# A change to a kernel

A Trainium2 kernel in raw Bass. Each change is traced through the code before it is run; then its result is given, and at the end why.

## The inputs

From the reference program:

~~~python
D_MODEL = 1024
BATCH = 1
SEQ = 512
DEPTH = 2
N_BRANCHES = 4
BRANCH_WIDTH = D_MODEL // 4
HEAD_DIM = 64
N_HEADS = BRANCH_WIDTH // HEAD_DIM
HGRN_CHUNK = 64
IDX_HEADS = 8
IDX_DIM = 32
TOPK_MAX = 256
Q_BLOCK = 128
ROPE_THETA = 10000.0
RWKV_W_LORA = 32
RWKV_A_LORA = 32
RWKV_V_LORA = 32
RWKV_G_LORA = 64
RWKV_COLS = 3 * BRANCH_WIDTH + RWKV_W_LORA + RWKV_A_LORA + RWKV_G_LORA
D_FF = 4 * D_MODEL
NORM_EPS = 1e-6
RWKV_GN_EPS = 64e-5
MASK_VALUE = -1e30
COL_SIZES = (
    BRANCH_WIDTH, BRANCH_WIDTH, BRANCH_WIDTH, BRANCH_WIDTH,
    BRANCH_WIDTH, BRANCH_WIDTH, BRANCH_WIDTH,
    IDX_HEADS * IDX_DIM, IDX_DIM, IDX_HEADS,
    RWKV_COLS,
    BRANCH_WIDTH, BRANCH_WIDTH, BRANCH_WIDTH, N_HEADS,
    N_BRANCHES * D_MODEL,
)
IN_COLS = sum(COL_SIZES)
kernel_name = 'hybrid_gated_hgrn2_dsa_rwkv7_fox'
F32 = jnp.float32
_drawn_inputs = setup_inputs
def setup_inputs(seed: int = 0) -> dict:
    key = jax.random.key(seed)
    ks = jax.random.split(key, 32)
    W = BRANCH_WIDTH
    def nrm(k, shape, scale):
        return scale * jax.random.normal(k, shape, F32)
    def gain(k, n):
        return 1.0 + nrm(k, (DEPTH, n), 0.02)
    return {
        'x': nrm(ks[0], (BATCH, SEQ, D_MODEL), 1.0),
        'norm_mix_pre': gain(ks[1], D_MODEL),
        'norm_mix_post': gain(ks[2], D_MODEL),
        'norm_mlp_pre': gain(ks[3], D_MODEL),
        'norm_mlp_post': gain(ks[4], D_MODEL),
        'w_in': nrm(ks[5], (DEPTH, D_MODEL, IN_COLS), D_MODEL ** -0.5),
        'w_branch': nrm(ks[6], (DEPTH, N_BRANCHES, W, D_MODEL), W ** -0.5),
        'w_out': nrm(ks[7], (DEPTH, D_MODEL, D_MODEL), D_MODEL ** -0.5),
        'hgrn_lb_logits': nrm(ks[8], (DEPTH, W), 1.0),
        'hgrn_norm_w': gain(ks[9], HEAD_DIM),
        'fox_f_bias': 2.0 + nrm(ks[10], (DEPTH, N_HEADS), 0.5),
        'rwkv_mu': jax.random.uniform(ks[11], (DEPTH, RWKV_COLS), F32),
        'rwkv_w0': -3.0 + nrm(ks[12], (DEPTH, W), 1.0),
        'rwkv_w2': nrm(ks[13], (DEPTH, RWKV_W_LORA, W), 0.5 * RWKV_W_LORA ** -0.5),
        'rwkv_a0': nrm(ks[14], (DEPTH, W), 0.5),
        'rwkv_a2': nrm(ks[15], (DEPTH, RWKV_A_LORA, W), RWKV_A_LORA ** -0.5),
        'rwkv_g2': nrm(ks[16], (DEPTH, RWKV_G_LORA, W), RWKV_G_LORA ** -0.5),
        'rwkv_k_k': 0.85 + nrm(ks[17], (DEPTH, W), 0.05),
        'rwkv_k_a': 1.0 + nrm(ks[18], (DEPTH, W), 0.05),
        'rwkv_r_k': nrm(ks[19], (DEPTH, N_HEADS, HEAD_DIM), 0.1),
        'rwkv_ln_w': gain(ks[20], W),
        'rwkv_ln_b': nrm(ks[21], (DEPTH, W), 0.02),
        'rwkv_v0': nrm(ks[22], (DEPTH - 1, W), 0.5),
        'rwkv_v1': nrm(ks[23], (DEPTH - 1, W, RWKV_V_LORA), W ** -0.5),
        'rwkv_v2': nrm(ks[24], (DEPTH - 1, RWKV_V_LORA, W), RWKV_V_LORA ** -0.5),
        'w_up': nrm(ks[25], (DEPTH, D_MODEL, D_FF), D_MODEL ** -0.5),
        'w_down': nrm(ks[26], (DEPTH, D_FF, D_MODEL), D_FF ** -0.5),
    }
def setup_inputs(seed=0):
    import zlib
    import numpy as np
    out = dict(_drawn_inputs(seed))
    spreads = {}
    factors = {'norm_mlp_pre': 2.72,
     'norm_mlp_post': 2.907,
     'hgrn_norm_w': 13.517,
     'rwkv_ln_w': 19.107,
     'rwkv_ln_b': 18.539,
     'norm_mix_post': 2.749,
     'fox_f_bias': 5.521,
     'rwkv_r_k': 4.058}
    for name, (base, spread) in spreads.items():
        noise = np.random.default_rng([zlib.crc32(name.encode()), seed]).standard_normal(out[name].shape)
        drawn = base * np.exp(spread * noise) if base else spread * noise
        out[name] = jnp.asarray(drawn.astype(out[name].dtype))
    for name, factor in factors.items():
        out[name] = (out[name] * factor).astype(out[name].dtype)
    return out
~~~

## The kernel

This version passes the check below. Parts that the changes do not touch are left out, as marked.

~~~python
import numpy as np
import concourse.bass as bass
from concourse import mybir
from contextlib import ExitStack
LAYERS, T, D = 2, 512, 1024
P = 128
KT = D // P
W = D // 4
HD = 64
H = W // HD
NT = T // P
FT = W // P
IH, IDIM, TOPK = 8, 32, min(256, T // 4)
DFF = 4 * D
QUARTERS = 4
EPS, GN_EPS = 1e-6, 64e-5
NEG = -8e30
TAKEN = -3e38
CH = KT * P
CHM = CH + FT * P
A_Q, A_F, A_I, A_G = 0, 256, 512, 768
B_Q, B_K, B_V, B_IQ, B_IK, B_IW = 1024, 1280, 1536, 1792, 2048, 2080
C_R, C_K, C_V, C_L = 2088, 2344, 2600, 2856
D_Q, D_K, D_V, D_F, GATE = 2984, 3240, 3496, 3752, 3756
SM_IK, SM_F, SM_IW = 0, 32, 64
PROJ_A = (("aq", "fm", 2), ("af", "fm", 2), ("ai", "tm", 2), ("ag", "fm", 2))
PROJ_B = (("bs", "fm", 1), ("bq", "fm", 2), ("bk", "fm", 2), ("biq", "fm", 2), ("bv", "tm", 2))
PROJ_C = (("cr", "fm", 2), ("ck", "fm", 2), ("cv", "fm", 2), ("cl", "fm", 1))
PROJ_D = (("dq", "fm", 2), ("dk", "fm", 2), ("dv", "tm", 2))
DENSE = []
# ... lines 31 to 37 left out
MLP0 = len(DENSE)
BANK0 = -MLP0 % 4
INDEX = {(n, i): k for k, (n, i, _, _) in enumerate(DENSE)}
TAKEN_BY = {e: [sum(x[3] == e for x in DENSE[:k + 1]) for k in range(MLP0)] for e in ("act", "dve")}
ACT0, DVE0 = TAKEN_BY["act"][-1], TAKEN_BY["dve"][-1]
CHUNK_OF = [sum(not x[0].startswith("branch") for x in DENSE[:k + 1]) - 1 for k in range(MLP0)]
LAST_OF_CHUNK = {c: k for k, c in enumerate(CHUNK_OF)}
MLP_CHUNK0 = CHUNK_OF[-1] + 1
CHUNKS = MLP_CHUNK0 + 16 * QUARTERS
NA, NB, NC, ND = (sum(n for _, _, n in x) for x in (PROJ_A, PROJ_B, PROJ_C, PROJ_D))
RUNS = (("proj", 0, 0, NA + NB + NC), ("merge", 0, NA + NB + NC, 2 * KT), ("proj", NA + NB + NC, NA + NB + NC + 2 * KT, ND),
# ... lines 49 to 56 left out
    at = 0
    def place(key, steps, limit):
        nonlocal at
        at = max(at, min(at + steps, END[INDEX[limit]]))
        reach[key], taken[key], gated[key] = at, at - TAKE_LAG, at - GATE_LAG
    def all_of(key, last):
        nonlocal at
        end = END[INDEX[last]]
        at = max(at, end)
        reach[key], taken[key], gated[key] = at, max(end, at - TAKE_LAG), max(end, at - GATE_LAG)
# ... lines 67 to 106 left out
TAKE_LAG, GATE_LAG = 4, 8
FILL = {"a_level": (8, 8, 8, 8, 8, 8, 8, 8), "a_keys": 2, "a_chunk": 2, "a_norm": 4, "b_rope": 2, "b_ix": 1, "b_topk": 5,
        "b_att": (1, 1), "c_start": 8, "c_prep": (4, 4, 4, 20), "c_mask": 3, "c_level": (1, 1), "c_out": (2, 2, 2), "c_norm": 4,
        "d_prep": 20, "d_att": (0, 0)}
REACH, TAKEN_TO, GATED_TO = schedule()
# ... lines 112 to 117 left out
NPAR = _n
PAR = NPAR + 256 + 64 + 256
# ... lines 120 to 124 left out
NCON = _n
LEVELS = [2 ** i for i in range(7)]
def constants():
# ... lines 128 to 133 left out
    def rot(dim):
        half, r = dim // 2, j % dim
        return np.where((r < half) & (i == j + half), -1.0, 0.0) + np.where((r >= half) & (i == j - half), 1.0, 0.0)
# ... lines 137 to 156 left out
    for k, dim in enumerate((HD, IDIM)):
        inv = (1.0 / (np.float32(10000.0) ** (np.arange(0, dim, 2, dtype=np.float32) / np.float32(dim)))).astype(np.float32)
        ang = np.arange(T, dtype=np.float32)[None, :] * inv[:, None]
        rope[:, 2 * k] = np.tile(np.cos(ang), (2 * P // dim, 1))
        rope[:, 2 * k + 1] = np.tile(np.sin(ang), (2 * P // dim, 1))
    return c, m.reshape(P, -1), rope.reshape(P, -1)
class Signal:
    def __init__(self, handle, name, per_layer):
        self.handle, self.name, self.per_layer, self.count = handle, name, per_layer, 0
    def at(self, layer, k):
        return self.handle, layer * self.per_layer + k
    def up(self, times=1):
        self.count += times
        return self.handle, 1
def trunk_kernel(nc, x_in, wproj, wmerge, wrest, par_in, con_in, mask_in, rope_in, out):
    f32, f32r, u8 = mybir.dt.float32, mybir.dt.float32r, mybir.dt.uint8
    ALU, ACT, AX = mybir.AluOpType, mybir.ActivationFunctionType, mybir.AxisListType
    nc.disable_value_cache = True
    MUL, ADD, SUB = ALU.mult, ALU.add, ALU.subtract
    ctx = ExitStack()
    with ctx:
        def sb(name, shape, dt=f32):
            return ctx.enter_context(nc.sbuf_tensor(name, shape, dt))
        signals = []
        def signal(name, per_layer):
            signals.append(Signal(ctx.enter_context(nc.semaphore(name)), name, per_layer))
            return signals[-1]
        x = sb("x", [P, KT, T])
        hn = [sb(f"hn_{n}", [P, KT, T], f32r) for n in ("hi", "lo")]
        y = [sb(f"y_{n}", [P, 2, FT, T], f32r) for n in ("hi", "lo")]
        wsl = sb("wsl", [P, 2, CHM])
        wsp = [sb(f"w_{n}", [P, 2, CHM], f32r) for n in ("hi", "lo")]
# ... lines 189 to 198 left out
        tmp = sb("tmp", [P, 4, T])
        rstd = sb("rstd", [P, T])
# ... lines 201 to 206 left out
        ps = [ctx.enter_context(nc.psum_tensor(f"bank{i}", [P, 512], f32)) for i in range(8)]
        def S(i, half=None):
            v = slab[:, i, :].rearrange("p (t n) -> p t n", t=FT)
            return v if half is None else v[:, half, :]
        def C(name, lo=0, hi=P, n=P):
            return con[lo:hi, CC[name]:CC[name] + n]
        def pcol(name, i=0, lo=0, hi=P):
            return par[lo:hi, PC[name] + i:PC[name] + i + 1]
        def heads(ap):
            return ap.rearrange("p (h t) -> p h t", h=H)
        def over_heads(ap):
            return ap[:, None, :].to_broadcast([P, H, P])
        def halves(ap, n, half):
            return ap.rearrange("p (b two n) -> p b two n", two=2, n=n)[:, :, half, :]
        def packed(ap, n):
            return ap.rearrange("p (b n) -> p b n", n=n)
        def level_half(side, k, n, half):
            m = (side * len(LEVELS) + k) * P
            v = halves(msk[:, m:m + P], n, half)
            return v[:, None, :, :].to_broadcast([P, H, P // (2 * n), n])
        def level(side, k):
            m = (side * len(LEVELS) + k) * P
            return over_heads(msk[:, m:m + P])
        def half(i):
            return slab[:, i // 2, (i % 2) * T:(i % 2 + 1) * T]
# ... lines 232 to 236 left out
        once = ctx.enter_context(nc.semaphore("tables_loaded"))
        x_loaded = ctx.enter_context(nc.semaphore("x_loaded"))
        masks_ready = ctx.enter_context(nc.semaphore("masks_ready"))
        cleared = ctx.enter_context(nc.semaphore("buffers_cleared"))
        carrier = ctx.enter_context(nc.semaphore("wait_carrier"))
        stored = ctx.enter_context(nc.semaphore("out_stored"))
        rope_in_ = signal("rope_loaded", 16)
        w_arrived = [ctx.enter_context(nc.semaphore(f"weights_arrived_{s}")) for s in range(2)]
# ... lines 245 to 247 left out
        dense_done = signal("dense_done", MLP0 + 16 * QUARTERS)
        w_hi_done = signal("weights_hi_ready", CHUNKS)
        w_split = signal("weights_split", CHUNKS)
        act_took = signal("act_took_dense", ACT0 + 8 * QUARTERS)
# ... lines 252 to 256 left out
        SUMMED = (KT, KT + 1, 2 * KT + 1, 2 * KT + 2)
        added = signal("squares_added", 2 * (KT - 1))
        rstd_done = signal("rstd_by_exp", 4)
        h_raw = signal("h_ready", 2 * KT)
        h_hi = signal("h_hi_ready", 2 * KT)
        h_ready = signal("h_split", 2 * KT)
        a_prep = signal("a_gate_logit_ready", 1)
        a_ln = signal("a_log_gate_ready", 1)
        a_diff = signal("a_decay_exponents_ready", 8)
# ... lines 266 to 347 left out
        u_ready = signal("hidden_ready", 4 + 8 * QUARTERS)
        block = ctx.enter_context(nc.Block())
        ONCE = 16 * 2
        @block.sync
        def _(sp):
            sp.dma_start(con[:, :], con_in).then_inc(once, 16)
            NM = 2 * len(LEVELS) * P
            sp.dma_start(slab[:, 0:2, :].rearrange("p a n -> p (a n)")[:, 0:NM], mask_in).then_inc(once, 16)
            sp.dma_start(x[:, :, :].rearrange("p k t -> p (k t)"), x_in).then_inc(x_loaded, 16)
            with sp.Fori(0, LAYERS) as layer:
                for name, at, first, count in RUNS:
                    src, size, per_layer = {"proj": (wproj, CH, NA + NB + NC + ND), "merge": (wmerge, CHM, 4 * KT),
                                            "rest": (wrest, CH, KT + 16 * QUARTERS)}[name]
                    with sp.Fori(0, count // 2) as pair:
                        for s in range(2):
                            row = sp.snap(layer * per_layer + 2 * pair + (at + s))
                            need = sp.snap(layer * CHUNKS + 2 * pair + (first + s + 1))
                            sp.wait_ge(w_split.handle, need)
                            sp.dma_start(wsl[:, s, 0:size],
                                         src[bass.ds(row, 1)].rearrange("a p n -> (a p) n")).then_inc(w_arrived[s], 16)
            sp.wait_ge(x_tiles.handle, LAYERS * 2 * KT + X0)
            sp.dma_start(out, x[:, :, :].rearrange("p k t -> p (k t)")).then_inc(stored, 16)
            sp.wait_ge(stored, 16)
        @block.tensor
        def _(pe):
# ... lines 373 to 375 left out
            with pe.Fori(0, LAYERS) as L:
                step = [0]
                def product3(o_, stat, mov, first, last):
                    mm(o_, stat[0], mov[0], start=first, stop=False)
                    mm(o_, stat[0], mov[1], start=False, stop=False)
                    return mm(o_, stat[1], mov[0], start=False, stop=last)
                def weights(c, off, k):
                    w0 = off + k * P
                    return [w[:, c % 2, w0:w0 + P] for w in wsp]
                def begin(d):
                    name, i, _, _ = DENSE[d]
                    n = int(name[-1]) if name.startswith("branch") else None
                    if n is None:
                        pe.wait_ge(*w_split.at(L, CHUNK_OF[d] + 3))
                    elif i == 0:
                        pe.wait_ge(*(y_ready.at(L, n // 2 + 1) if n % 2 == 0 else at_o.at(L, (n // 2 + 1) * NT)))
                    if d >= 4:
                        taker = DENSE[d - 4][3]
                        pe.wait_ge(*{"act": act_took, "dve": dve_took}[taker].at(L, TAKEN_BY[taker][d - 4]))
                def dense(place_):
                    for s_ in range(step[0], REACH[place_]):
# ... lines 397 to 399 left out
                        if k == 0:
                            begin(d)
                        if d == 0:
                            pe.wait_ge(*h_ready.at(L, k + 1))
                        if name == "out" and i == 0:
                            pe.wait_ge(*m_split.at(L, k + 1))
                        o_ = ps[(BANK0 + d) % 4]
# ... lines 407 to 417 left out
                        if s_ + 1 == END[d]:
                            ins.then_inc(*dense_done.up())
                    step[0] = REACH[place_]
                def norm_sum(j, m):
                    pe.wait_ge(*squared.at(L, j * KT + m + 1))
                    mm(ps[4][:, :], C("ones"), tmp[:, m % 2, :], start=m == 0, stop=m == KT - 1).then_inc(*sumsq.up())
                def norm_total(j):
                    pe.wait_ge(*added.at(L, (j + 1) // 2 * (KT - 1)))
                    mm(ps[4][:, :], C("ones"), rstd[:, :], start=True, stop=True).then_inc(*sumsq.up())
                def norm_sums(j):
                    for m in range(KT):
                        norm_sum(j, m)
                def attention(which, q, k, v, pt):
                    base = 16 * which
                    def logits(i):
                        b, h = divmod(i, H)
                        lo = (h % 2) * HD
                        n = (b + 1) * P
                        if i >= 2:
                            pe.wait_ge(*at_mx.at(L, base + i - 1))
                        last = which == 0
                        ins = mm(ps[4 + i % 2][:, 0:n], q[lo:lo + HD, h // 2, b * P:(b + 1) * P],
                                 k[lo:lo + HD, h // 2, 0:n], start=True, stop=last)
                        if not last:
                            ins = mm(ps[4 + i % 2][:, b * P:n], C("ident"), C("cneg"), start=False, stop=True)
                        ins.then_inc(*at_lg.up())
                    def outputs(i):
                        b, h = divmod(i, H)
                        pe.wait_ge(*at_pt.at(L, base + i + 1))
                        if h == 0 and (b >= 2 or which):
                            pe.wait_ge(*at_o.at(L, which * NT + b - 1))
                        lo, o0 = (h % 2) * HD, b % 2 * 256 + h // 2 * P
                        for j in range(b + 1):
                            ins = mm(ps[7][lo:lo + HD, o0:o0 + P], v[:, j, h * HD:(h + 1) * HD],
                                     S(pt + i % 4 // 2, i % 2)[:, j * P:(j + 1) * P], start=j == 0, stop=j == b)
                        if h == H - 1:
                            ins.then_inc(*at_pv.up())
                    logits(0)
                    logits(1)
                    for i in range(16):
                        if i + 2 < 16:
                            logits(i + 2)
                        dense(("bd"[which] + "_att", i, 0))
                        pe.wait_ge(*at_p.at(L, base + i + 1))
                        if i:
                            pe.wait_ge(*at_pt.at(L, base + i))
                        for j in range(i // H + 1):
                            ins = pe.transpose(ps[6][:, j * P:(j + 1) * P], S(6 + i % 4 // 2, i % 2)[:, j * P:(j + 1) * P],
                                               C("ident"))
                        ins.then_inc(*at_tr.up())
                        if i:
                            outputs(i - 1)
                        dense(("bd"[which] + "_att", i, 1))
                    outputs(15)
# ... lines 472 to 504 left out
                AT = [slab[:, 16 + c // 2, (c % 2) * T:(c % 2 + 1) * T] for c in range(NT)]
# ... lines 506 to 604 left out
                RT, AA, KK, BB = S(6), S(7), S(8), S(5)
                tm = [slab[:, i, :].rearrange("p (c n) -> p c n", c=NT) for i in (1, 2, 4)]
                LTm, MTm, RBm, RKm, X_, XT_, R_, *PPs = c_halves
                for c in range(NT):
# ... lines 609 to 625 left out
                    for lv in range(1, 7):
# ... lines 627 to 635 left out
                        PP = PPs[lv % 2]
# ... lines 637 to 663 left out
                    U_ = R_[:, 256:512]
# ... lines 665 to 701 left out
                pe.wait_ge(*d_bcu.at(L, H))
                pe.wait_ge(*act_took.at(L, TAKEN_BY["act"][INDEX[("dv", 1)]]))
                attention(1, S(10), S(11), slab[:, 12, :].rearrange("p (c n) -> p c n", c=NT), 8)
                dense("rest")
# ... lines 706 to 708 left out
                with pe.Fori(0, QUARTERS) as q:
                    for j in range(16):
                        up = j < 8
                        pe.wait_ge(*w_split.at(L, q * 16 + (MLP_CHUNK0 + j + 3)))
                        if j < 4:
                            pe.wait_ge(*dve_took.at(L, q * 8 + (DVE0 - 8 + j + 5)))
                        elif j < 12:
                            pe.wait_ge(*act_took.at(L, q * 8 + (ACT0 + j - 3)))
                        else:
                            pe.wait_ge(*dve_took.at(L, q * 8 + (DVE0 + j - 11)))
                        for k in range(KT):
                            if j == 0:
                                pe.wait_ge(*h_ready.at(L, KT + k + 1))
                            if j == 8:
                                pe.wait_ge(*u_ready.at(L, q * 8 + (4 + k + 1)))
                            ins = product3(ps[j % 4][:, :], weights(j, 0, k), [v[:, k, :] for v in (hn if up else u)],
                                           k == 0, k == KT - 1)
                        ins.then_inc(*dense_done.up(QUARTERS))
                norm_total(3)
        @block.scalar
        def _(act):
            fn = act.activation
            def link(ins, sig=act_step):
                ins.then_inc(*sig.up())
                act.wait_ge(*sig.at(L, sig.count))
            act.wait_ge(once, ONCE)
            act.wait_ge(x_loaded, 16)
            act.wait_ge(cleared, 1)
            with act.Fori(0, LAYERS) as L:
                def hi_part(c):
                    act.wait_ge(w_arrived[c % 2], L * (8 * CHUNKS) + 16 * (c // 2 + 1))
                    if c >= 2:
                        act.wait_ge(*dense_done.at(L, LAST_OF_CHUNK[c - 2] + 1))
                    size = CHM if DENSE[LAST_OF_CHUNK[c]][0].startswith("branch") else CH
                    fn(wsp[0][:, c % 2, 0:size], wsl[:, c % 2, 0:size], ACT.Copy).then_inc(*w_hi_done.up())
                def copy(o_, scale=1.0):
                    return lambda b_: fn(o_, b_, ACT.Copy, scale=scale)
                def tokens(slab_i, i):
                    return lambda b_: fn(slab[:, slab_i, :].rearrange("p (c n) -> p c n", c=NT)[:, :, i * P:(i + 1) * P],
                                         b_.rearrange("p (c n) -> p c n", c=NT), ACT.Copy)
                def forget(i):
                    def go(b_):
                        fn(S(2, i), b_, ACT.Sigmoid)
                        return fn(S(1, i), b_, ACT.Sigmoid, scale=-1.0)
                    return go
                def out_gate(i):
                    def go(b_):
                        fn(S(3, i), b_, ACT.Copy)
                        return fn(S(19, i), b_, ACT.Sigmoid)
                    return go
# ... lines 759 to 765 left out
                def take(place_):
                    while place[0] < MLP0:
                        d = place[0]
                        name, i, _, _ = DENSE[d]
                        gate = name.startswith("gate")
                        if END[d + gate] > TAKEN_TO[place_]:
                            break
                        act.wait_ge(*dense_done.at(L, d + 1))
                        b_ = ps[(BANK0 + d) % 4][:, :]
                        if gate:
                            g_ = TAKEN_BY["dve"][d + 1]
                            if g_ > 2:
                                act.wait_ge(*product.at(L, g_ - 2))
                            ins = fn(tmp[:, g_ % 2, :], b_, ACT.Sigmoid)
                        elif name == "out":
                            if i >= 3:
                                act.wait_ge(*added.at(L, i - 2))
                            elif i:
                                act.wait_ge(*product.at(L, 4 * KT))
                            fn(tmp[:, i % 2, :] if i else rstd[:, :], b_, ACT.Square).then_inc(*squared.up())
                            ins = fn(mix[:, i, :], b_, ACT.Copy)
                        else:
                            ins = to_sbuf[name](i)(b_)
                        ins.then_inc(*act_took.up())
                        if gate:
                            act.wait_ge(*dense_done.at(L, d + 2))
                        if CHUNK_OF[d] + 2 < MLP_CHUNK0:
                            hi_part(CHUNK_OF[d] + 2)
                        place[0] = d + 1 + gate
                def norm_hi(j):
                    for m in range(KT):
                        act.wait_ge(*h_raw.at(L, j * KT + m + 1))
                        fn(hn[0][:, m, :], tmp[:, 2 + m % 2, :], ACT.Copy).then_inc(*h_hi.up())
                        if j == 0 and m == 2:
                            hi_part(1)
                def norm_rstd(j):
                    act.wait_ge(*sumsq.at(L, SUMMED[j]))
                    link(fn(rstd[:, :], ps[4][:, :], ACT.Ln, scale=1.0 / D, bias=C("eps", n=1)))
                    fn(rstd[:, :], rstd[:, :], ACT.Exp, scale=-0.5).then_inc(*rstd_done.up())
                def attention(which, pt):
                    base = 16 * which
                    def transposed(i):
                        b = i // H
                        act.wait_ge(*at_tr.at(L, base + i + 1))
                        fn(S(pt + i % 4 // 2, i % 2)[:, 0:(b + 1) * P], ps[6][:, 0:(b + 1) * P], ACT.Copy)\
                            .then_inc(*at_pt.up())
                        take(("bd"[which] + "_att", i, 1))
                    for i in range(16):
                        b, h = divmod(i, H)
                        n = (b + 1) * P
                        buf = S(6 + i % 4 // 2, i % 2)
                        act.wait_ge(*at_mx.at(L, base + i + 1))
                        fn(buf[:, 0:n], buf[:, 0:n], ACT.Exp, scale=-1.0, bias=col[:, 1, i % 4:i % 4 + 1],
                           accum_out=col[:, 2, i % 4:i % 4 + 1]).then_inc(*at_ex.up())
                        if i:
                            transposed(i - 1)
                        if i % H == 1 and i > 1:
                            attn_out(which, i // H - 1)
                    transposed(15)
                    attn_out(which, NT - 1)
                def attn_out(which, b):
                    act.wait_ge(*at_pv.at(L, which * NT + b + 1))
                    if b == 0 and which:
                        act.wait_ge(*dense_done.at(L, INDEX[("branch1", KT - 1)] + 1))
                    fn(y[0][:, 1, :, b * P:(b + 1) * P], ps[7][:, b % 2 * 256:b % 2 * 256 + 256].rearrange("p (t n) -> p t n", t=FT),
                       ACT.Copy).then_inc(*y_hi.up())
                for m in range(KT):
                    act.wait_ge(*x_tiles.at(L, m + 2))
                    if m >= 2:
                        act.wait_ge(*sumsq.at(L, m - 1))
                    fn(tmp[:, m % 2, :], x[:, m, :], ACT.Square).then_inc(*squared.up())
                act.wait_ge(*x_tiles.at(L, X0))
                act.dma_start(par[:, :], par_in[bass.ds(L, 1)].rearrange("a p n -> (a p) n")).then_inc(par_loaded.handle, 16)
                par_loaded.count += 16
                norm_rstd(0)
                hi_part(0)
                norm_hi(0)
                act.wait_ge(*lb_in.at(L, 1))
                fn(col[:, 7, 0:4], col[:, 6, 0:4], ACT.Exp).then_inc(*lb_exp.up())
# ... lines 845 to 847 left out
                E = slab[:, 5, :]
# ... lines 849 to 857 left out
                for c in range(NT):
                    act.wait_ge(*a_tr.at(L, c + 1))
                    fn(kh_[:, c, :], ps[4][:, 0:256], ACT.Copy).then_inc(*a_tr_used.up())
                    take(("a_keys", c + 1))
                for c in range(NT):
# ... lines 863 to 874 left out
                act.wait_ge(*y_ready.at(L, 1))
                act.dma_start(slab[:, 0:2, :].rearrange("p a n -> p (a n)"), rope_in).then_inc(rope_in_.handle, 16)
                rope_in_.count += 16
                take(("b_rope", 0))
# ... lines 879 to 884 left out
                for b in range(1, NT):
                    for j in range(IH):
                        n = (b + 1) * P
                        act.wait_ge(*b_ix.at(L, n_ix + 1))
                        if n_ix >= 2:
                            act.wait_ge(*b_acc.at(L, n_ix - 1))
                        fn(S(3, n_ix % 2)[:, 0:n], ps[4 + n_ix % 2][:, 0:n], ACT.Relu).then_inc(*b_relu.up())
                        n_ix += 1
                        take(("b_ix", n_ix - 1))
# ... lines 894 to 929 left out
                X_, XT_, R_ = c_halves[4:7]
                for c in range(NT):
                    take(("c_mask", c))
                    for k_ in range(11):
                        act.wait_ge(*c_xx.at(L, 11 * c + k_ + 1))
                        n = LEVELS[k_ // 2 + 1]
                        tgt, bk, side = (X_, 5, 0) if k_ % 2 == 0 and k_ < 10 else (XT_, 6, 1)
                        fn(halves(tgt, n, side), packed(ps[bk][:, 0:256], n), ACT.Copy).then_inc(*c_xxu.up())
                        if k_ % 2 or k_ == 10:
                            take(("c_level", c, k_ // 2 + 1, 1))
                    act.wait_ge(*c_b.at(L, c + 1))
                    rhs_ = R_[:, 0:256].rearrange("p (t two v) -> p t two v", two=2, v=HD)
                    fn(rhs_[:, :, 0, :], ps[7][:, 0:P].rearrange("p (t v) -> p t v", v=HD), ACT.Copy)
                    fn(rhs_[:, :, 1, :], ps[4][:, 0:P].rearrange("p (t v) -> p t v", v=HD), ACT.Copy).then_inc(*c_bu.up())
                    take(("c_out", c, 0))
                    act.wait_ge(*c_u.at(L, c + 1))
                    fn(R_[:, 256:512], ps[5][:, 0:256], ACT.Copy).then_inc(*c_uu.up())
                    take(("c_out", c, 1))
                    act.wait_ge(*c_y.at(L, c + 1))
# ... lines 949 to 965 left out
                for h in range(H):
                    act.wait_ge(*d_bc.at(L, h + 1))
                    fn(S(14 + h // 2, h % 2), ps[4 + h][:, :], ACT.Copy).then_inc(*d_bcu.up())
                take(("d_prep", 1))
                attention(1, 8)
                take("rest")
                norm_rstd(1)
                for m in range(KT):
                    act.wait_ge(*x_tiles.at(L, X0 + m + 1))
                    if m >= 2:
                        act.wait_ge(*sumsq.at(L, SUMMED[1] + m - 1))
                    fn(tmp[:, m % 2, :], x[:, m, :], ACT.Square).then_inc(*squared.up())
                norm_rstd(2)
                norm_hi(1)
                with act.Fori(0, QUARTERS) as q:
                    for j in range(16):
                        c = MLP_CHUNK0 + j
                        act.wait_ge(w_arrived[c % 2], L * (8 * CHUNKS) + q * 128 + 16 * (c // 2 + 1))
                        act.wait_ge(*dense_done.at(L, q * 16 + (MLP0 + j - 1)))
                        fn(wsp[0][:, j % 2, 0:CH], wsl[:, j % 2, 0:CH], ACT.Copy).then_inc(*w_hi_done.up(QUARTERS))
                        if 2 <= j < 10:
                            m = j - 2
                            act.wait_ge(*u_ready.at(L, q * KT + m + 1))
                            fn(tmp[:, m % 4, :], ps[m % 4][:, :], ACT.Relu).then_inc(*act_took.up(QUARTERS))
                for m in range(KT):
                    act.wait_ge(*dve_took.at(L, DVE0 + 8 * 3 + m + 1))
                    if m >= 3:
                        act.wait_ge(*added.at(L, KT - 1 + m - 2))
                    fn(tmp[:, m % 2, :] if m else rstd[:, :], acc[:, m, :], ACT.Square).then_inc(*squared.up())
                norm_rstd(3)
        @block.gpsimd
        def _(pool):
            pool.memset(v1st[:, :, :], 0.0).then_inc(cleared, 1)
            pool.wait_ge(once, ONCE)
            pool.sem_inc(w_split.handle, 2)
            with pool.Fori(0, LAYERS) as L:
                def carry_wait():
                    pool.sem_inc(carrier, 1)
                def lo_part(c):
                    pool.wait_ge(*w_hi_done.at(L, c + 1))
                    size = CHM if DENSE[LAST_OF_CHUNK[c]][0].startswith("branch") else CH
                    raw, (hi, lo) = wsl[:, c % 2, 0:size], (w[:, c % 2, 0:size] for w in wsp)
                    pool.tensor_tensor(lo, raw, hi.bitcast(f32), SUB).then_inc(*w_split.up())
                def add_square(j, m):
                    pool.wait_ge(*squared.at(L, j * KT + m + 1))
                    if m > 1:
                        pool.wait_ge(*added.at(L, j // 2 * (KT - 1) + m - 1))
                    pool.tensor_tensor(rstd[:, :], rstd[:, :], tmp[:, m % 2, :], ADD).then_inc(*added.up())
                first_out = CHUNK_OF[INDEX[("out", 0)]]
                for c in range(MLP_CHUNK0):
                    lo_part(c)
                    if c - 2 > first_out:
                        add_square(1, c - 2 - first_out)
                    for d in range(MLP0):
                        if DENSE[d][0].startswith("branch") and CHUNK_OF[d] == c - 2:
                            i_ = TAKEN_BY["dve"][d] - 1
                            pool.wait_ge(*product.at(L, i_ + 1))
                            m = DENSE[d][1]
                            if DENSE[d][0] == "branch0":
                                carry_wait()
                                pool.tensor_copy(acc[:, m, :], tmp[:, 2 + i_ % 2, :]).then_inc(*merged.up())
                            else:
                                pool.tensor_tensor(acc[:, m, :], acc[:, m, :], tmp[:, 2 + i_ % 2, :], ADD)\
                                    .then_inc(*merged.up())
                for m in (KT - 2, KT - 1):
                    add_square(1, m)
                pool.wait_ge(*m_split.at(L, KT))
                carry_wait()
                pool.memset(acc[:, :, :], 0.0).then_inc(*acc0.up())
                pool.wait_ge(*acc0.at(L, 1))
                for _ in range(4):
                    pool.sem_inc(*u_ready.up())
                with pool.Fori(0, QUARTERS) as q:
                    for j in range(16):
                        pool.wait_ge(*w_hi_done.at(L, q * 16 + (MLP_CHUNK0 + j + 1)))
                        pool.tensor_tensor(wsp[1][:, j % 2, 0:CH], wsl[:, j % 2, 0:CH], wsp[0][:, j % 2, 0:CH].bitcast(f32), SUB)\
                            .then_inc(*w_split.up(QUARTERS))
                for m in range(1, KT):
                    add_square(3, m)
        @block.vector
        def _(dve):
            tt, ts, stt = dve.tensor_tensor, dve.tensor_scalar, dve.scalar_tensor_tensor
            def link(ins, sig=dve_step):
                ins.then_inc(*sig.up())
                dve.wait_ge(*sig.at(L, sig.count))
# ... lines 1051 to 1053 left out
            NM = 2 * len(LEVELS) * P
# ... lines 1055 to 1057 left out
            with dve.Fori(0, LAYERS) as L:
                def carry_wait():
                    dve.sem_inc(carrier, 1)
                def norm_h(j, gain):
                    dve.wait_ge(*rstd_done.at(L, j + 1))
                    for m in range(KT):
                        n_ = j // 2 * KT + m
                        if m >= 2:
                            dve.wait_ge(*h_ready.at(L, n_ - 1))
                        stt(tmp[:, 2 + m % 2, :], x[:, m, :], pcol(gain, m), rstd[:, :], MUL, MUL).then_inc(*h_raw.up())
                        if m:
                            norm_lo(n_ - 1)
                    norm_lo(n_)
                def norm_lo(n_):
                    m = n_ % KT
                    dve.wait_ge(*h_hi.at(L, n_ + 1))
                    tt(hn[1][:, m, :], tmp[:, 2 + m % 2, :], hn[0][:, m, :].bitcast(f32), SUB).then_inc(*h_ready.up())
                def residual(j, src, gain):
                    dve.wait_ge(*rstd_done.at(L, j + 1))
                    base = dve_step.count
                    def add(m):
                        dve.wait_ge(*dve_step.at(L, base + m + 1))
                        tt(x[:, m, :], x[:, m, :], src[:, m, :], ADD).then_inc(*x_tiles.up())
                    for m in range(KT):
                        stt(src[:, m, :], src[:, m, :], pcol(gain, m), rstd[:, :], MUL, MUL).then_inc(*dve_step.up())
                        if m:
                            add(m - 1)
                    add(KT - 1)
                def split(src, hi, lo, sig):
                    link(dve.tensor_copy(hi, src))
                    tt(lo, src, hi.bitcast(f32), SUB).then_inc(*sig.up())
                place = [0]
                def gated(place_):
                    while place[0] < MLP0 and END[place[0]] <= GATED_TO[place_]:
                        d = place[0]
                        if DENSE[d][3] == "dve":
                            g_ = TAKEN_BY["dve"][d]
                            dve.wait_ge(*dense_done.at(L, d + 1))
                            dve.wait_ge(*act_took.at(L, TAKEN_BY["act"][d]))
                            if g_ > 2:
                                dve.wait_ge(*merged.at(L, g_ - 2))
# ... lines 1099 to 1103 left out
                def split_merged(m):
                    dve.wait_ge(*merged.at(L, 3 * KT + m + 1))
                    split(acc[:, m, :], u[0][:, m, :], u[1][:, m, :], m_split)
                def blocks(ap, n):
                    return ap.rearrange("p (b two n) -> p b two n", two=2, n=n)
# ... lines 1109 to 1112 left out
                tt(col[:, 6, 0:2], lb0, col[:, 5, 0:2], SUB)
                tt(col[:, 6, 2:4], lb1, col[:, 5, 0:2], SUB).then_inc(*lb_in.up())
                dve.wait_ge(*lb_exp.at(L, 1))
                link(tt(col[:, 5, 2:4], col[:, 7, 0:2], col[:, 7, 2:4], ADD))
                link(dve.reciprocal(col[:, 5, 4:6], col[:, 5, 2:4]))
                link(stt(lb[:, 0, :], col[:, 7, 2:4], pcol("flag"), col[:, 5, 4:6], MUL, MUL))
                link(ts(lb[:, 1, :], lb[:, 0, :], -1.0, 1.0, MUL, ADD))
                dve.wait_ge(*act_took.at(L, TAKEN_BY["act"][INDEX[("ag", 1)]]))
                for t in range(FT):
                    ins = ts(S(1, t), S(1, t), lb[:, 1, t:t + 1], None, MUL)
# ... lines 1123 to 1134 left out
                AT = [slab[:, 16 + c // 2, (c % 2) * T:(c % 2 + 1) * T] for c in range(NT)]
                def exponents(n):
                    bb, ee = blocks(b_, n), blocks(E, n)
                    nb = FT * T // (2 * n)
                    beta = bb[:, :, 0, n - 1:n].to_broadcast([P, nb, n])
                    tt(ee[:, :, 0, :], beta, bb[:, :, 0, :], SUB)
                    tt(ee[:, :, 1, :], bb[:, :, 1, :], beta, SUB).then_inc(*a_diff.up())
# ... lines 1142 to 1199 left out
                def scores(b):
                    return S(4 + (b - 1) // 2, (b - 1) % 2)[:, 0:(b + 1) * P]
# ... lines 1202 to 1237 left out
                    def out_lo(b):
                        dve.wait_ge(*y_hi.at(L, which * NT + b + 1))
                        tb = slice(b * P, (b + 1) * P)
                        tt(y[1][:, 1, :, tb], ps[7][:, b % 2 * 256:b % 2 * 256 + 256].rearrange("p (t n) -> p t n", t=FT),
                           y[0][:, 1, :, tb].bitcast(f32), SUB).then_inc(*at_o.up())
                    def probs(i):
                        n = (i // H + 1) * P
                        buf = S(6 + i % 4 // 2, i % 2)[:, 0:n]
                        dve.wait_ge(*at_ex.at(L, base + i + 1))
                        link(dve.reciprocal(col[:, 6, i % 4:i % 4 + 1], col[:, 2, i % 4:i % 4 + 1]))
                        ts(buf, buf, col[:, 6, i % 4:i % 4 + 1], None, MUL).then_inc(*at_p.up())
# ... lines 1249 to 1335 left out
                    def by_parity(ap, par):
                        return ap.rearrange("p (t two n) -> p t two n", two=2, n=P)[:, :, par, :]
# ... lines 1338 to 1419 left out
                        def chained(ins, sig=dve_step):
                            per_quarter = 8 * 2 if sig is dve_step else 8
                            base_ = sig.count
                            ins.then_inc(*sig.up())
                            dve.wait_ge(*sig.at(L, q * per_quarter + base_ + 1))
# ... lines 1425 to 1437 left out
    def chunk(w):
        return w.reshape(-1, P, w.shape[1]).transpose(1, 0, 2).reshape(P, -1)
# ... lines 1440 to 1464 left out
        def put(name, v):
            v = v.reshape(-1, P).T
            par[l, :, PC[name]:PC[name] + v.shape[1]] = v
# ... lines 1468 to 1484 left out
def kernel(**inputs):
# ... lines 1486 to 1494 left out
    args = [nc.dram_tensor(k, v.shape, mybir.dt.from_np(v.dtype), kind="ExternalInput").ap() for k, v in arrays.items()]
    args.append(nc.dram_tensor("out", (P, KT * T), mybir.dt.float32, kind="ExternalOutput").ap())
# ... lines 1497 to 1501 left out
~~~

## The check

Each version is built for the chip and then run in the instruction-level simulator with its race detector on. The run must end, and the outputs must be finite and agree with the reference within bounds. A version can fail by a data race, a semaphore race, a deadlock, NaN or inf, wrong values, a read of memory that it has not written, or a refusal by the build. The simulator fills memory that was never written with NaN and refuses most reads of bytes that still belong to an earlier tile. The race detector takes semaphore waits and drains, with what follows from them, as order. Queue order serves between TensorE's matmuls and transposes, except in the row-tile case below; on another engine it does not order a compute instruction's write after an earlier compute instruction's read, whatever the distance. It also counts as data races, when nothing orders them, two engines on one PSUM bank and 32-partition quadrant, reads included; two matmuls from different row tiles of one tiling mode into one bank and quadrant; and two Pool instructions in which different Q7 cores both read or both write the same 16 partitions, the cores being counted from each operand's start partition. A wait on an engine's compute instruction covers its earlier compute instructions. Most reads of SBUF or PSUM bytes last written under another tensor's name are refused, padding included.

## Change 1, to the kernel above

~~~diff
--- before.py
+++ after.py
@@ -259,7 +259,8 @@
         rstd_done = signal("rstd_by_exp", 4)
         h_raw = signal("h_ready", 2 * KT)
         h_hi = signal("h_hi_ready", 2 * KT)
-        h_ready = signal("h_split", 2 * KT)
+        h_ready = signal("h_even_split", KT)
+        h_odd = signal("h_odd_split", KT)
         a_prep = signal("a_gate_logit_ready", 1)
         a_ln = signal("a_log_gate_ready", 1)
         a_diff = signal("a_decay_exponents_ready", 8)
@@ -365,6 +366,9 @@
                             sp.wait_ge(w_split.handle, need)
                             sp.dma_start(wsl[:, s, 0:size],
                                          src[bass.ds(row, 1)].rearrange("a p n -> (a p) n")).then_inc(w_arrived[s], 16)
+            for s in range(2):
+                sp.wait_ge(w_split.handle, LAYERS * CHUNKS + s + 1)
+                sp.dma_start(wsl[:, s, 0:CH], wproj[s:s + 1].rearrange("a p n -> (a p) n")).then_inc(w_arrived[s], 16)
             sp.wait_ge(x_tiles.handle, LAYERS * 2 * KT + X0)
             sp.dma_start(out, x[:, :, :].rearrange("p k t -> p (k t)")).then_inc(stored, 16)
             sp.wait_ge(stored, 16)
@@ -400,7 +404,7 @@
                         if k == 0:
                             begin(d)
                         if d == 0:
-                            pe.wait_ge(*h_ready.at(L, k + 1))
+                            pe.wait_ge(*(h_odd if k % 2 else h_ready).at(L, k // 2 + 1))
                         if name == "out" and i == 0:
                             pe.wait_ge(*m_split.at(L, k + 1))
                         o_ = ps[(BANK0 + d) % 4]
@@ -718,7 +722,7 @@
                             pe.wait_ge(*dve_took.at(L, q * 8 + (DVE0 + j - 11)))
                         for k in range(KT):
                             if j == 0:
-                                pe.wait_ge(*h_ready.at(L, KT + k + 1))
+                                pe.wait_ge(*(h_odd if k % 2 else h_ready).at(L, (KT + k) // 2 + 1))
                             if j == 8:
                                 pe.wait_ge(*u_ready.at(L, q * 8 + (4 + k + 1)))
                             ins = product3(ps[j % 4][:, :], weights(j, 0, k), [v[:, k, :] for v in (hn if up else u)],
@@ -734,12 +738,14 @@
             act.wait_ge(once, ONCE)
             act.wait_ge(x_loaded, 16)
             act.wait_ge(cleared, 1)
+            for c in range(2):
+                act.wait_ge(w_arrived[c], 16)
+                fn(wsp[0][:, c, 0:CH], wsl[:, c, 0:CH], ACT.Copy).then_inc(w_hi_done.handle, 1)
             with act.Fori(0, LAYERS) as L:
                 def hi_part(c):
                     act.wait_ge(w_arrived[c % 2], L * (8 * CHUNKS) + 16 * (c // 2 + 1))
-                    if c >= 2:
-                        act.wait_ge(*dense_done.at(L, LAST_OF_CHUNK[c - 2] + 1))
-                    size = CHM if DENSE[LAST_OF_CHUNK[c]][0].startswith("branch") else CH
+                    act.wait_ge(*dense_done.at(L, LAST_OF_CHUNK[c - 2] + 1))
+                    size = CHM if c in LAST_OF_CHUNK and DENSE[LAST_OF_CHUNK[c]][0].startswith("branch") else CH
                     fn(wsp[0][:, c % 2, 0:size], wsl[:, c % 2, 0:size], ACT.Copy).then_inc(*w_hi_done.up())
                 def copy(o_, scale=1.0):
                     return lambda b_: fn(o_, b_, ACT.Copy, scale=scale)
@@ -789,15 +795,13 @@
                         ins.then_inc(*act_took.up())
                         if gate:
                             act.wait_ge(*dense_done.at(L, d + 2))
-                        if CHUNK_OF[d] + 2 < MLP_CHUNK0:
+                        if CHUNK_OF[d] + 1 < MLP_CHUNK0:
                             hi_part(CHUNK_OF[d] + 2)
                         place[0] = d + 1 + gate
                 def norm_hi(j):
                     for m in range(KT):
                         act.wait_ge(*h_raw.at(L, j * KT + m + 1))
-                        fn(hn[0][:, m, :], tmp[:, 2 + m % 2, :], ACT.Copy).then_inc(*h_hi.up())
-                        if j == 0 and m == 2:
-                            hi_part(1)
+                        fn(hn[0][:, m, :], tmp[:, m % 4, :], ACT.Copy).then_inc(*h_hi.up())
                 def norm_rstd(j):
                     act.wait_ge(*sumsq.at(L, SUMMED[j]))
                     link(fn(rstd[:, :], ps[4][:, :], ACT.Ln, scale=1.0 / D, bias=C("eps", n=1)))
@@ -838,7 +842,6 @@
                 act.dma_start(par[:, :], par_in[bass.ds(L, 1)].rearrange("a p n -> (a p) n")).then_inc(par_loaded.handle, 16)
                 par_loaded.count += 16
                 norm_rstd(0)
-                hi_part(0)
                 norm_hi(0)
                 act.wait_ge(*lb_in.at(L, 1))
                 fn(col[:, 7, 0:4], col[:, 6, 0:4], ACT.Exp).then_inc(*lb_exp.up())
@@ -970,6 +973,7 @@
                 attention(1, 8)
                 take("rest")
                 norm_rstd(1)
+                hi_part(MLP_CHUNK0 + 1)
                 for m in range(KT):
                     act.wait_ge(*x_tiles.at(L, X0 + m + 1))
                     if m >= 2:
@@ -979,14 +983,13 @@
                 norm_hi(1)
                 with act.Fori(0, QUARTERS) as q:
                     for j in range(16):
-                        c = MLP_CHUNK0 + j
-                        act.wait_ge(w_arrived[c % 2], L * (8 * CHUNKS) + q * 128 + 16 * (c // 2 + 1))
-                        act.wait_ge(*dense_done.at(L, q * 16 + (MLP0 + j - 1)))
+                        c = MLP_CHUNK0 + j + 2
+                        act.wait_ge(*dense_done.at(L, q * 16 + (MLP0 + j + 1)))
+                        if j < 8:
+                            act.wait_ge(*u_ready.at(L, q * KT + j + 1))
+                            fn(tmp[:, j % 4, :], ps[j % 4][:, :], ACT.Relu).then_inc(*act_took.up(QUARTERS))
+                        act.wait_ge(w_arrived[j % 2], L * (8 * CHUNKS) + q * 128 + 16 * (c // 2 + 1))
                         fn(wsp[0][:, j % 2, 0:CH], wsl[:, j % 2, 0:CH], ACT.Copy).then_inc(*w_hi_done.up(QUARTERS))
-                        if 2 <= j < 10:
-                            m = j - 2
-                            act.wait_ge(*u_ready.at(L, q * KT + m + 1))
-                            fn(tmp[:, m % 4, :], ps[m % 4][:, :], ACT.Relu).then_inc(*act_took.up(QUARTERS))
                 for m in range(KT):
                     act.wait_ge(*dve_took.at(L, DVE0 + 8 * 3 + m + 1))
                     if m >= 3:
@@ -998,12 +1001,16 @@
             pool.memset(v1st[:, :, :], 0.0).then_inc(cleared, 1)
             pool.wait_ge(once, ONCE)
             pool.sem_inc(w_split.handle, 2)
+            for c in range(2):
+                pool.wait_ge(w_hi_done.handle, c + 1)
+                pool.tensor_tensor(wsp[1][:, c, 0:CH], wsl[:, c, 0:CH], wsp[0][:, c, 0:CH].bitcast(f32), SUB)\
+                    .then_inc(w_split.handle, 1)
             with pool.Fori(0, LAYERS) as L:
                 def carry_wait():
                     pool.sem_inc(carrier, 1)
                 def lo_part(c):
                     pool.wait_ge(*w_hi_done.at(L, c + 1))
-                    size = CHM if DENSE[LAST_OF_CHUNK[c]][0].startswith("branch") else CH
+                    size = CHM if c in LAST_OF_CHUNK and DENSE[LAST_OF_CHUNK[c]][0].startswith("branch") else CH
                     raw, (hi, lo) = wsl[:, c % 2, 0:size], (w[:, c % 2, 0:size] for w in wsp)
                     pool.tensor_tensor(lo, raw, hi.bitcast(f32), SUB).then_inc(*w_split.up())
                 def add_square(j, m):
@@ -1011,8 +1018,14 @@
                     if m > 1:
                         pool.wait_ge(*added.at(L, j // 2 * (KT - 1) + m - 1))
                     pool.tensor_tensor(rstd[:, :], rstd[:, :], tmp[:, m % 2, :], ADD).then_inc(*added.up())
+                def norm_lo(n_):
+                    m = n_ % KT
+                    pool.wait_ge(*h_hi.at(L, n_ + 1))
+                    pool.tensor_tensor(hn[1][:, m, :], tmp[:, m % 4, :], hn[0][:, m, :].bitcast(f32), SUB).then_inc(*h_odd.up())
                 first_out = CHUNK_OF[INDEX[("out", 0)]]
-                for c in range(MLP_CHUNK0):
+                for m in range(1, KT, 2):
+                    norm_lo(m)
+                for c in range(2, MLP_CHUNK0 + 2):
                     lo_part(c)
                     if c - 2 > first_out:
                         add_square(1, c - 2 - first_out)
@@ -1027,17 +1040,17 @@
                             else:
                                 pool.tensor_tensor(acc[:, m, :], acc[:, m, :], tmp[:, 2 + i_ % 2, :], ADD)\
                                     .then_inc(*merged.up())
-                for m in (KT - 2, KT - 1):
-                    add_square(1, m)
                 pool.wait_ge(*m_split.at(L, KT))
                 carry_wait()
                 pool.memset(acc[:, :, :], 0.0).then_inc(*acc0.up())
                 pool.wait_ge(*acc0.at(L, 1))
                 for _ in range(4):
                     pool.sem_inc(*u_ready.up())
+                for m in range(1, KT, 2):
+                    norm_lo(KT + m)
                 with pool.Fori(0, QUARTERS) as q:
                     for j in range(16):
-                        pool.wait_ge(*w_hi_done.at(L, q * 16 + (MLP_CHUNK0 + j + 1)))
+                        pool.wait_ge(*w_hi_done.at(L, q * 16 + (MLP_CHUNK0 + j + 3)))
                         pool.tensor_tensor(wsp[1][:, j % 2, 0:CH], wsl[:, j % 2, 0:CH], wsp[0][:, j % 2, 0:CH].bitcast(f32), SUB)\
                             .then_inc(*w_split.up(QUARTERS))
                 for m in range(1, KT):
@@ -1062,16 +1075,15 @@
                     dve.wait_ge(*rstd_done.at(L, j + 1))
                     for m in range(KT):
                         n_ = j // 2 * KT + m
-                        if m >= 2:
-                            dve.wait_ge(*h_ready.at(L, n_ - 1))
-                        stt(tmp[:, 2 + m % 2, :], x[:, m, :], pcol(gain, m), rstd[:, :], MUL, MUL).then_inc(*h_raw.up())
-                        if m:
+                        if m >= 4:
+                            dve.wait_ge(*(h_odd if m % 2 else h_ready).at(L, (n_ - 4) // 2 + 1))
+                        stt(tmp[:, m % 4, :], x[:, m, :], pcol(gain, m), rstd[:, :], MUL, MUL).then_inc(*h_raw.up())
+                        if m % 2:
                             norm_lo(n_ - 1)
-                    norm_lo(n_)
                 def norm_lo(n_):
                     m = n_ % KT
                     dve.wait_ge(*h_hi.at(L, n_ + 1))
-                    tt(hn[1][:, m, :], tmp[:, 2 + m % 2, :], hn[0][:, m, :].bitcast(f32), SUB).then_inc(*h_ready.up())
+                    tt(hn[1][:, m, :], tmp[:, m % 4, :], hn[0][:, m, :].bitcast(f32), SUB).then_inc(*h_ready.up())
                 def residual(j, src, gain):
                     dve.wait_ge(*rstd_done.at(L, j + 1))
                     base = dve_step.count
~~~

### Trace

1. The hunks in order.
- `h_ready` is renamed to per-layer KT, and `h_odd` (KT) is added, one semaphore more.
- SP gets two trailing loads of `wproj[0:1]` and `wproj[1:2]` into `wsl`.
- PE waits for `hn` by parity in `dense` (d == 0) and at MLP j == 0.
- ACT gets a prologue writing `wsp[0]` for chunks 0 and 1. `hi_part` always waits on `dense_done` and guards `size`. The limit in `take` becomes `CHUNK_OF[d] + 1 < MLP_CHUNK0`.
- `norm_hi` reads `tmp[:, m % 4, :]` and loses `hi_part(1)`. `hi_part(0)` goes.
- `hi_part(MLP_CHUNK0 + 1)` comes after `norm_rstd(1)`. The MLP loop handles the chunk two ahead, with Relu first.
- Pool gets a prologue for `wsp[1]`, a `norm_lo` for odd tiles, and a chunk loop over 2..MLP_CHUNK0+1. The separate `add_square(1, KT-2)` and `add_square(1, KT-1)` are gone. Its MLP wait rises by 2.
- DVE `norm_h` uses four slots and splits only even tiles.

2. Sizes. NA, NB, NC, ND are 8, 9, 7, 6, so there are 30 projection chunks. The merge source has 4*KT = 32 rows and the rest source starts with KT = 8 rows for "out". MLP_CHUNK0 = 70 and CHUNKS = 134. The "out" chunks are 62..69, so `first_out` = 62. The removed code agrees: its loop ended at c = 69 with m = 69-2-62 = 5, and the removed tail then did m = 6 and 7.

3. Do the `w_split` counts still match? Pool adds 2, then 1 for each of chunks 0 and 1, giving 4. PE needs c + 3, so 3 for chunk 0. SP needs c + 1 before loading chunk c, which is the split of c - 2. The layer loop adds 134 splits (chunks 2..135). The trailing SP loads wait for 269 and 270; 269 means the split of chunk 266, index 132 of layer 1. These counts hold.

4. `w_hi_done`: the prologue gives 2. `take` now calls `hi_part` for chunks 2..70 (CHUNK_OF[d] = 0..68), which is 69 increments, so the value after chunk 70 is 71. `hi_part(71)` makes it 72. The MLP loop adds 64, giving 136 = 134 + 2. Totals per layer are 134, right as sums; where each increment stands is taken up in step 8.

5. Is `LAST_OF_CHUNK[c - 2]` in range? c runs 2..71, so the keys are 0..69. For c = 70 and 71 `c in LAST_OF_CHUNK` is false, and `size` is CH. It closes on that guard, with the same guard in `lo_part`.

6. Four-slot `tmp` in `norm_h`, j = 0. Slots 0 and 1 last held squares read by `norm_sum`. `norm_rstd(0)` waits for sumsq 8, and DVE waits for `rstd_done`, so those reads are over. m = 4 waits `h_ready` 1, m = 5 waits `h_odd` 1, m = 6 waits `h_ready` 2, m = 7 waits `h_odd` 2. Each split waits for `h_hi` of its tile, so ACT's read of the slot is covered too. For j = 2, n_ = 12 gives (12-4)//2+1 = 5, the first even split of the second norm. PE at MLP k = 0 waits (8+0)//2+1 = 5, and at k = 7 waits `h_odd` 15//2+1 = 8. The parities and counts agree.

7. Is Pool's `norm_lo` legal and placed well? All its operands are in SBUF, and `h_hi` orders both the `tmp` write (through `h_raw`) and the `hn[0]` write before it. At layer start ACT's path to the first five `h_hi` increments no longer needs Pool: `norm_rstd(0)` then `norm_hi(0)`, with chunks 0 and 1 already done; the later ones need Pool's splits of tiles 1 and 3, which wait for `h_hi` 2 and 4. No cycle lies there.

8. The end of Pool's chunk loop. The lines are `lo_part(c)`, then `if c - 2 > first_out: add_square(1, c - 2 - first_out)`. By hand: c = 65 gives m = 1, c = 69 gives m = 5, c = 70 gives m = 6, c = 71 gives m = 7. The seventh addition therefore stands behind `lo_part(71)`, which waits `w_hi_done.at(L, 72)`. Who raises 72?

9. In ACT, `take("rest")` takes "out" 6 (chunk 68) and calls `hi_part(70)`, making 71. For "out" 7 (chunk 69) the test 69 + 1 < 70 is false, so nothing more is raised. Next come `norm_rstd(1)` and only then `hi_part(MLP_CHUNK0 + 1)`. Thus 72 needs `norm_rstd(1)` to get past its wait.

10. `norm_rstd(1)` begins with `act.wait_ge(*sumsq.at(L, SUMMED[1]))`, that is 9. Eight come from the first norm's `norm_sum` calls. The ninth is `norm_total(1)`; its call is in an omitted line after `dense("rest")`, but its body is printed: `pe.wait_ge(*added.at(L, (j + 1) // 2 * (KT - 1)))`, which is `added` 7. Could the ninth come from the later norm's sums? Those wait for `squared` at 2*KT + m + 1 = 17, raised by ACT's x squares, which also stand after `norm_rstd(1)`. It cannot.

11. `added` 7 in layer 0 is raised only by the seventh `add_square`, m = 7 at c = 71. Before that Pool has done m = 1..6, so `added` is 6. The circle is complete: Pool waits for `w_hi_done` 72, ACT waits for `sumsq` 9, PE waits for `added` 7, and Pool's addition is behind its own wait. The Trainium skill's architecture overview says each engine has its own instruction stream and they meet only through semaphores, so nothing lets Pool go past its wait to the addition. The removed tail did these two additions without any wait on chunk 71.

12. Could another increment reach 72? `w_hi_done` is raised only in ACT's prologue, `hi_part` and ACT's MLP loop; the MLP loop is later still. `sumsq` and `added` have no other printed sources. DVE's residual 1 waits for `rstd_done` 2 and stops as well.

13. Is anything met earlier? Chunk 2's `wsp[0]` write waits for `w_arrived`, which implies the split of chunk 0, and for the last matmul of chunk 0. The gate sigmoids reuse `tmp` slots 0 and 1 after matmuls that needed every `hn` tile, hence every read of those slots by both splitters. The "out" squares wait `added` i - 2, at most 5 for i = 7, and m = 5 needs only chunk 69's hi part, issued on taking "out" 5. So the run comes as far as the second norm.

14. MLP loop, briefly: ACT at j waits `dense_done` MLP0 + j + 1, does Relu for j < 8, then the chunk two ahead; Pool waits 70 + j + 3, matching chunk 72 + j. The counts agree, but this code is not reached.

15. Weighing: the four-way circle in layer 0 between Pool, ACT and PE holds on every schedule, since all its edges are semaphore waits and program order. No race was found ahead of it. The forecast is a deadlock, met at the second norm of layer 0.

Verdict before the run: it deadlocks (chance of passing: 2 in 100).

### Result

The version deadlocked.

~~~text
DeadlockException: Deadlock detected!
simulate(): machine quiescent with 13 timeline(s) still parked — deadlock:
  Core 0: ACT waits for PE, PE waits for PL, PL waits for ACT.
  The program has branches, so an instruction said to be still to come may never run.
  Core 0: ACT is stuck at I-10046 (Activation, kernel.py:807): sum_of_squares (Sem119) is 8 and must be >= 9. PE I-334 (Matmult, kernel.py:427) adds 1 on each pass of its loop, and PE is stuck in that loop at I-6182; 17 more instructions would add to it.
  Core 0: PE is stuck at I-6182 (Matmult, kernel.py:430): squares_added (Sem120) is 6 and must be >= 7. PL I-11307 (TensorTensor, kernel.py:1020) adds 1 on each pass of its loop, and PL is stuck in that loop at I-11398; 13 more instructions would add to it.
  Core 0: PL is stuck at I-11398 (TensorTensor, kernel.py:1015): weights_hi_ready (Sem112) is 71 and must be >= 72. ACT I-7213 (Activation, kernel.py:749) adds 1 on e
~~~

## Trying a fix

Steps 8 to 11 found this fault: `sumsq` is 8 of 9, `added` 6 of 7, `w_hi_done` 71 of 72, although the message is cut in its PL line. The repair can raise 72 without `sumsq` 9; chunk 71's hi part needs nothing from `norm_rstd(1)`, so it goes first.

~~~diff
--- before.py
+++ after.py
@@ -973,6 +973,6 @@
                 attention(1, 8)
                 take("rest")
+                hi_part(MLP_CHUNK0 + 1)
                 norm_rstd(1)
-                hi_part(MLP_CHUNK0 + 1)
                 for m in range(KT):
                     act.wait_ge(*x_tiles.at(L, X0 + m + 1))
~~~

`hi_part(71)` needs the load of chunk 71, released by the split of chunk 69, and the last matmul of chunk 69, already awaited in `take("rest")`. Both come before the seventh addition, so `w_hi_done` reaches 72, then `added` 7 and `sumsq` 9. No count changes. The risk is the code that the deadlock hid: the second norm's four slots, the MLP loop two chunks ahead and the layer change. Their printed counts and reuse waits agree; omitted DVE lines leave some doubt. Chance of passing: 85 in 100.

The patched version passed the check.

The run confirms that chunk 71's hi part can go before the norm, and that the hidden counts hold in the simulator; the patched version was not run on a chip. The patch cures the cycle and keeps every other line of the change. On ACT, `norm_rstd(1)` now stands behind chunk 71's arrival and copy. Pool's loop is another place: the last `add_square` could stand before `lo_part(c)`.

## Why change 1 failed

The deciding rule comes from the code and the message: each engine follows its program order, and no other increment can satisfy these waits. The older kernel made the last two additions after a loop ending at c = 69, so no later chunk's split stood before them. The architecture page gives each engine its own stream joined by semaphores, so a chip would hang too (not run).

The trace in hindsight. The forecast was right. Steps 8 to 11 decided it, and they hold. One wording is off: step 15 calls the circle four-way, but it has three semaphore waits on three engines, joined by program order. Step 10 rested partly on an omitted call of `norm_total(1)`; the message confirms it, with PE stuck in that wait. Step 13's view that nothing is met earlier is settled as far as the first run reached. The counts of steps 3 and 14, for the trailing loads and the MLP loop, lie beyond the stop; the patched version keeps those lines and completes. The trace named no second fault, and the run of the patched version showed none.

To carry over. When a prefetch is moved further ahead and loop tails are folded into the longer loop, list for each last trip which engine raises the awaited count and what that engine waits for first. An item of work that this engine needs before it raises that count, directly or through another engine, must not stand behind the new wait.
